# A change to a kernel

A Trainium2 kernel in Tile. Each change is traced through the code before it is run; then its result is given, and at the end why.

## The inputs

From the reference program:

~~~python
D_MODEL = 1024
BATCH = 1
SEQ = 256
DEPTH = 1
GRID_W = 64
CTX_LEN = 256
RET_HEADS = 8
RET_QK_DIM = 128
RET_V_DIM = 256
RET_QK = RET_HEADS * RET_QK_DIM
RET_V = RET_HEADS * RET_V_DIM
RET_CHUNK = 128
ROPE_BASE = 10000.0
CONV_DIM = D_MODEL
CONV_WIDTH = 31
N_BRANCHES = 2
N_GROUPS = 4
EXPERTS_PER_GROUP = 8
N_EXPERTS = N_GROUPS * EXPERTS_PER_GROUP
EXPERT_TOP_K = 2
EXPERT_FF = 512
LN_EPS = 1e-5
ALPHA = (2.0 * DEPTH) ** 0.25
BETA = (8.0 * DEPTH) ** -0.25
Q_OFF = 0
K_OFF = Q_OFF + RET_QK
V_OFF = K_OFF + RET_QK
G_OFF = V_OFF + RET_V
GLU_OFF = G_OFF + RET_V
GATE_OFF = GLU_OFF + 2 * CONV_DIM
IN_COLS = GATE_OFF + N_BRANCHES * D_MODEL
DEPTH_2 = 2
N_MIXERS = 2
RMS_EPS = 1e-6
GMLP_EXPAND = 2
GMLP_WIDTH = GMLP_EXPAND * D_MODEL
GMLP_CHUNK = 128
GMLP_GROUPS = 8
GMLP_GROUP_WIDTH = GMLP_WIDTH // GMLP_GROUPS
HEAD_DIM = 64
HEADS_PER_GROUP = D_MODEL // HEAD_DIM
DILATED_GROUPS = ((128, 1), (512, 4), (2048, 16))
N_DIL_GROUPS = len(DILATED_GROUPS)
def setup_inputs(seed=0):
    out = dict(first_inputs(seed))
    for name, value in second_inputs(seed + 1).items():
        if name != "x":
            out[name + "_2"] = value
    return out
def setup_inputs(seed=0):
    import zlib
    import numpy as np
    out = dict(_drawn_inputs(seed))
    spreads = {}
    factors = {'b_ada': 5.249,
     'b_in': 8.0,
     'conv_dw_b': 8.0,
     'conv_ln_g': 26.051,
     'conv_ln_b': 49.476,
     'b_conv_out': 32.61,
     'b_mix_out': 21.913,
     'b_router_grp': 22.998,
     'b_router_exp': 28.041,
     'a_ln_b_2': 5.443,
     'ret_decay_fwd': 3.601,
     'ret_decay_bwd': 3.572,
     'ln1_b': 2.957,
     'ln2_b': 3.235}
    for name, (base, spread) in spreads.items():
        noise = np.random.default_rng([zlib.crc32(name.encode()), seed]).standard_normal(out[name].shape)
        drawn = base * np.exp(spread * noise) if base else spread * noise
        out[name] = __import__('jax').numpy.asarray(drawn.astype(out[name].dtype))
    for name, factor in factors.items():
        out[name] = (out[name] * factor).astype(out[name].dtype)
    return out
~~~

## The kernel

This version passes the check below. Parts that the changes do not touch are left out, as marked.

~~~python
from contextlib import ExitStack
import numpy as np
import concourse.bass as bass
import concourse.tile as tile
from concourse import mybir
from concourse.bass import ds
from concourse._compat import with_exitstack
F32 = mybir.dt.float32
F32R = mybir.dt.float32r
BF = mybir.dt.bfloat16
I32 = mybir.dt.int32
U32 = mybir.dt.uint32
AF = mybir.ActivationFunctionType
OP = mybir.AluOpType
AX = mybir.AxisListType
PSUM = bass.MemoryType.PSUM
# ... lines 17 to 20 left out
RMS_EPS = 1e-6
RET_SCALE = 128.0 ** -0.5
NE = 32
# ... lines 24 to 41 left out
CA = {}
_n = 0
for _name, _cols in (("ident", 128), ("iota", 64), ("upper", 128)):
# ... lines 45 to 59 left out
def _order():
# ... lines 61 to 70 left out
    o += [("gate", m) for m in range(8)]
# ... lines 72 to 89 left out
def tile_block(ctx: ExitStack, tc: tile.TileContext, W, pk, rows, ca, cb, cc, xc, x, cv, dec, wr, wst, bst, out):
    nc = tc.nc
    V, G, A, T = nc.vector, nc.gpsimd, nc.scalar, nc.tensor
    base = ctx.enter_context(tc.tile_pool(name="base", bufs=1))
    ring = ctx.enter_context(tc.tile_pool(name="ring", bufs=RING))
    small = ctx.enter_context(tc.tile_pool(name="small", bufs=3))
# ... lines 96 to 109 left out
    def wtile(*key, cuts=1):
        t = ring.tile([128, 2048], F32, name="w", tag="w")
        n = 2048 // cuts
        for i in range(cuts):
            fetch(t[:, i * n:(i + 1) * n], W[AT[key]][:, i * n:(i + 1) * n])
        return t
    pkt = base.tile([128, PK_COLS - PK_EARLY], F32)
    cat = base.tile([128, CA["upper"]], F32)
    ident = cat[:, CA["ident"]:CA["ident"] + 128]
    iota = cat[:, CA["iota"]:CA["iota"] + 64]
    mhalf = base.tile([128, 2], F32)
# ... lines 121 to 126 left out
    def rstd_of(var, eps, n):
        e = small.tile([128, 2], F32, name="var_e")
        ve = V.tensor_scalar(e[:, :n], var, eps, None, op0=OP.add)
        r = small.tile([128, 2], F32, name="rstd")
# ... lines 131 to 133 left out
    parts, high, low, hold = [], [], [], []
    def after(ins):
        return tc.issue_after(ins.ins) if ins else ExitStack()
    def two_tiles(pool, bufs):
        return lambda: (pool.tile([128, 1024], F32R, name=n, bufs=bufs) for n in ("h_w", "l_w"))
    def split(src, idle=False, ha=None, la=None):
        h, l = parts[-1]()
        with after(ha):
            high[:] = [A.copy(h, src)]
        with after(pows[0] if idle else hold.pop() if hold else la):
            low[:] = [(G if idle else V).tensor_tensor(l, src, h.bitcast(F32), op=OP.subtract)]
        return h, l
    def mm3(ps, sh, sl, mh, ml, start, stop):
        T.matmul(ps, sh, mh, start=start, stop=False)
        T.matmul(ps, sh, ml, start=False, stop=False)
        return T.matmul(ps, sl, mh, start=False, stop=stop)
    def product_by_tokens(po, name, nt, yh, yl):
        for i in range(nt):
            w = wtile(name, i)
            sp = [split(w[:, q * 1024:(q + 1) * 1024]) for q in range(2)]
            for q, b in ((0, 0), (0, 1), (1, 0), (1, 1)) if i < nt - 1 else ((0, 0), (1, 0), (0, 1), (1, 1)):
# ... lines 155 to 157 left out
                for n in range(2):
                    ns = slice(n * 512, (n + 1) * 512)
                    mm3(po[b][n], yh[:, c, sl], yl[:, c, sl], wh[:, ns], wl[:, ns], c == 0, c == 2 * nt - 1)
    def layer_norm_stats(r, width=1024):
        n = width // 512
        st = small.tile([128, 4, 6], F32, name="bst")
        for i in range(n):
            V.bn_stats(st[:, i, :], r[:, i * 512:(i + 1) * 512])
        mv = small.tile([128, 2], F32, name="mv")
# ... lines 167 to 169 left out
    ps1 = ps1_cm.enter_context(tc.tile_pool(name="ps1", bufs=1, space=PSUM, reuse_waits="tile"))
# ... lines 171 to 183 left out
    A.activation(cs[:, :, 0:2], cvt, AF.Silu)
    mod = base.tile([128, 48, 2], F32)
    def ada(nb, name="mm", bufs=4):
        ps = ps1.tile([128, 512], F32, name=name, bufs=bufs)
        for half in range(2):
            w = wtile("ada", nb, half, cuts=KN["CUT"][nb] if half else 1)
            for g in range(4):
                T.matmul(ps[32 * g:32 * g + 32, :], cs[:, 4 * half + g, :], w[:, g * 512:(g + 1) * 512],
                         start=half == 0, stop=half == 1, tile_position=(0, 32 * g))
# ... lines 193 to 196 left out
        A.copy(ev, ps)
        pt = ps1.tile([128, 4, 128], F32, name="tr")
        for m in range(4):
            T.transpose(pt[:, m, :], ev[:, m * 128:(m + 1) * 128], ident)
        sl = slice(4 * nb, 4 * nb + 4)
        V.tensor_reduce(mod[:, sl, :], pt.rearrange("p m (g r) -> p m r g", g=4)[:, :, 0:2, :], axis=AX.X, op=OP.add)
        V.scalar_tensor_tensor(mod[:, sl, :], mod[:, sl, :], 1.0 if nb in (2, 3) else 0.0,
                               pvs("b_ada", 4, 4 * nb)[:, :, None].to_broadcast([128, 4, 2]), op0=OP.add, op1=OP.add)
    def ada_t(n):
        w = wtile("adat", n)
        done = low[0]
        if evac[0]:
            done, evac[0] = evac[0], None
        for i in range(2):
            wi = w[:, i * 1024:(i + 1) * 1024]
            c = 16 + 2 * n + i
            with after(done):
                done = V.tensor_tensor_reduce(wi, wi, srow, 1.0, 0.0, op0=OP.mult, op1=OP.add, accum_out=mod[:, c, 0:1])
        hold.append(done)
    def modulate(half, xt, j):
        for k in range(4):
# ... lines 218 to 222 left out
            if j:
                A.activation(t, src, AF.Identity, scale=sc_, bias=sh_)
            else:
                V.tensor_scalar(t, src, sc_, sh_, op0=OP.mult, op1=OP.add)
            A.activation(uh[half][:, k, sl], src, AF.Identity, scale=sc_, bias=sh_)
            V.tensor_tensor(ul[half][:, k, sl], t, uh[half][:, k, sl].bitcast(F32), op=OP.subtract)
# ... lines 229 to 234 left out
    for name, n, bufs in ORDER:
# ... lines 236 to 242 left out
    for half in range(2):
# ... lines 244 to 250 left out
        for k in range(4):
            sc_ = mod[:, 8 + 4 * half + k, 0:1]
            h = uh[half][:, k, 256:512]
            with after(high[0] if half else None):
                A.activation(h, xt[:, k, :], AF.Copy, scale=sc_)
            V.scalar_tensor_tensor(ul[half][:, k, 256:512], xt[:, k, :], sc_, h.bitcast(F32), op0=OP.mult,
                                   op1=OP.subtract)
# ... lines 258 to 275 left out
    def conv_step(n):
        with after(low[0] if n < 1000 else None):
# ... lines 278 to 295 left out
    ws, pss = [], []
    for m in range(NX):
# ... lines 298 to 302 left out
        ws.append(w)
# ... lines 304 to 306 left out
    for half in range(2):
        modulate(half, xts[half], 0)
    bsh = s0.tile([128, NX, 2], F32)
    for m in range(NX):
        psh = ps1.tile([128, 2, 128], F32, name="o")
        wv = ws[m].rearrange("p (i c n) -> p i c n", i=2, c=8)
        for c in range(8):
            g = c % 4
            T.matmul(psh[32 * g:32 * g + 32], mod[:, c, 0:1].to_broadcast([128, 32]), wv[:, :, c, :], start=c < 4,
                     stop=c >= 4, tile_position=(0, 32 * g))
        ev = s0.tile([128, 512], F32, name="ada_ev", bufs=2)
        A.copy(ev[:, 0:256], psh.rearrange("p i n -> p (i n)"))
        pt = ps1.tile([128, 2, 128], F32, name="tr")
        for i in range(2):
            T.transpose(pt[:, i, :], ev[:, i * 128:(i + 1) * 128], ident)
        V.tensor_reduce(bsh[:, m, :], pt.rearrange("p m (g r) -> p m r g", g=4)[:, :, 0, :], axis=AX.X, op=OP.add)
# ... lines 323 to 338 left out
    A.activation(le, le, AF.Exp, scale=-1.0)
    V.tensor_scalar(ls, le, 2.0, None, op0=OP.add)
    V.reciprocal(ls, ls)
    V.tensor_tensor(le, le, ls, op=OP.mult)
    V.tensor_tensor(ls, le, le, op=OP.mult)
    V.memset(lp, 1.0 / 23.0)
    for k in range(21, 0, -2):
        V.tensor_tensor(lp, lp, ls, op=OP.mult)
        V.tensor_scalar(lp, lp, 1.0 / k, None, op0=OP.add)
    V.tensor_tensor(le, le, lp, op=OP.mult)
    V.tensor_scalar(lx, lx, 0.0, None, op0=OP.min)
    V.scalar_tensor_tensor(lg, le, -2.0, lx, op0=OP.mult, op1=OP.add)
    def ret_qk(r, hook):
        qk = sr.tile([128, 4, 256], F32, name="qk")
        kc = sr.tile([128, 2, 256], F32, name="kc")
        for i in range(2):
            w = wtile("qk", r, i)
            for a in range(2):
# ... lines 357 to 365 left out
                if hook and 2 * i + a == 1:
                    hook()
        return qk, kc
    def ret_rope(r, qk, kc):
# ... lines 370 to 375 left out
        V.tensor_tensor(qk, qk, cosb, op=OP.mult)
        with after(evac[0]):
            V.tensor_tensor(qk, qk, sw, op=OP.add)
    def ret_v(r, bv, hook):
        v = sr.tile([128, 4, 512], F32, name="v")
        pss = [ps1.tile([128, 512], F32, name="mm", bufs=4) for _ in range(4)]
        for half in range(2):
            w = wtile("v", r, half)
            for q in range(2):
# ... lines 385 to 389 left out
                for cq, tb in sorted(order, key=lambda o: o[1]) if half and q else order:
                    c = 4 * half + 2 * q + cq
                    ns, sl = slice(cq * 512, (cq + 1) * 512), slice(tb * 128, (tb + 1) * 128)
                    mm3(pss[tb], uh[half][:, c % 4, sl], ul[half][:, c % 4, sl], wh[:, ns], wl[:, ns], c == 0, c == 7)
                if 2 * half + q == KN["HQ"][r > 0]:
                    hook()
# ... lines 396 to 398 left out
    def ret_decay(hd):
        e1 = sr.tile([128, 768], F32, name="e1")
        e2 = sr.tile([128, 768], F32, name="e2")
        A.activation(e1, cbs("ef", 768), AF.Exp, scale=lg[:, hd:hd + 1])
        A.activation(e2, cbs("eb", 768), AF.Exp, scale=lg[:, 8 + hd:9 + hd])
# ... lines 404 to 419 left out
        V.scalar_tensor_tensor(P, pS, RET_SCALE, M, op0=OP.mult, op1=OP.mult)
        return P
    def ret_out(hd, P, v):
# ... lines 423 to 428 left out
        st = small.tile([128, 2, 6], F32, name="hst")
        mv = small.tile([128, 2, 2], F32, name="hmv")
# ... lines 431 to 435 left out
        nb = small.tile([128, 2], F32, name="nb")
        V.scalar_tensor_tensor(nb, mv[:, :, 0], -1.0, rs, op0=OP.mult, op1=OP.mult)
        for ib in range(2):
            A.activation(nrm[:, ib, :], po[:, ib, :], AF.Identity, scale=rs[:, ib:ib + 1], bias=nb[:, ib:ib + 1])
        return nrm
    def ret_gated(a, nrm, gs, rh, rl):
        pt = ps1.tile([128, 2, 256], F32, name="tr")
        for vc in range(2):
            for ib in range(2):
                T.transpose(pt[:, vc, ib * 128:(ib + 1) * 128], nrm[:, ib, vc * 128:(vc + 1) * 128], ident)
# ... lines 446 to 448 left out
        A.copy(rh[:, sl, :], rt)
        V.tensor_tensor(rl[:, sl, :], rt, rh[:, sl, :].bitcast(F32), op=OP.subtract)
    def ret_gate(r, i, gs):
        w = wtile("g", r, i)
        for a in range(2):
# ... lines 454 to 457 left out
            A.activation(gs[:, 2 * i + a, :], ps, AF.Silu, bias=pv("b_g", 4 * r + 2 * i + a))
            yield
    evac = [None]
    def ret_project(r, rh, rl, hook=None):
        for i in range(2):
            w = wtile("ro", r, i)
            for q in range(2):
                wh, wl = split(w[:, q * 1024:(q + 1) * 1024])
                conv_step(0)
                if hook and i and q:
                    hook()
# ... lines 469 to 473 left out
                ysl = ya[:, 4 * i + 2 * q:4 * i + 2 * q + 2, :]
                if r == 0:
                    evac[:] = [V.tensor_copy(ysl, ps)]
                else:
                    evac[:] = [V.tensor_tensor(ysl, ysl, ps, op=OP.add)]
    srow = row(s0, "c")
    A.activation(srow, srow, AF.Silu)
    for r in range(4):
# ... lines 482 to 493 left out
        gate = (x for i in range(2) for x in ret_gate(r, i, gs))
        next(gate)
        n0 = ret_out(2 * r, P[0], v)
        P.append(ret_scores(1, qk, kc, M[1]))
        for _ in range(KN["NG"][r]):
            next(gate)
        ret_gated(0, n0, gs, rh, rl)
        n1 = ret_out(2 * r + 1, P[1], v)
        for _ in gate:
# ... lines 503 to 505 left out
    def first_gate():
        if not first:
            first.append(wtile("gate", 0))
# ... lines 509 to 531 left out
    keep = ctx.enter_context(tc.tile_pool(name="keep", bufs=1, side="right", reuse_waits="tile"))
    mk_cm = ExitStack()
    mk = mk_cm.enter_context(tc.tile_pool(name="mk", bufs=1, side="right", reuse_waits="tile"))
    late_cm = ExitStack()
    late = late_cm.enter_context(tc.tile_pool(name="late", bufs=1, side="right", reuse_waits="tile"))
    m1 = s1_cm.enter_context(tc.tile_pool(name="m1", bufs=1, reuse_waits="tile"))
    gtf = mk.tile([128, 1024], F32)
# ... lines 539 to 568 left out
    def router():
        for half in range(2):
# ... lines 571 to 583 left out
        for c in range(8):
            A.activation(rT[:, c, :], rT[:, c, :], AF.Identity, scale=ALPHA, bias=gb_[:, c:c + 1])
    def conv_norm():
        for b in range(2):
            st = small.tile([128, 4, 6], F32, name="bst")
            for i in range(2):
                pt = ps1.tile([128, 512], F32, name="mm", bufs=4)
                for k in range(4):
                    T.transpose(pt[:, k * 128:(k + 1) * 128], cacc[:, 4 * i + k, b * 128:(b + 1) * 128], ident)
                V.bn_stats(st[:, i, :], pt)
                A.copy(cz[:, b, i * 512:(i + 1) * 512], pt)
            mv = small.tile([128, 2], F32, name="mv")
            V.bn_aggr(mv, st[:, :2, :])
            rs = rstd_of(mv[:, 1:2], LN_EPS, 1)
            V.tensor_scalar(cz[:, b, :], cz[:, b, :], mv[:, 0:1], rs[:, 0:1], op0=OP.subtract, op1=OP.mult)
# ... lines 599 to 601 left out
        for m in range(8):
            if m in (2, 4, 6):
                yield
            pt = ps1.tile([128, 256], F32, name=("tr", "o")[m % 2])
            for b in range(2):
                T.transpose(pt[:, b * 128:(b + 1) * 128], cz[:, b, m * 128:(m + 1) * 128], ident)
            t = cz[:, :, m * 128:(m + 1) * 128]
            A.activation(t, pt.rearrange("p (b n) -> p b n", b=2), AF.Silu, scale=pv("cln_g", m), bias=pv("cln_b", m))
            h = zh[:, m, :].rearrange("p (b n) -> p b n", b=2)
            A.copy(h, t)
            V.tensor_tensor(zs[0][:, m, :].rearrange("p (b n) -> p b n", b=2), t, h.bitcast(F32), op=OP.subtract)
    tiles = [keep.tile([128, 2048], F32, name="w", tag="acc")]
    fetch(tiles[0], W[AT["moe", 0]])
# ... lines 615 to 617 left out
    def moe_tiles(n):
        while len(tiles) < n:
            pool, tag, bufs = SLOTS[(len(tiles) - 1) % len(SLOTS)]
            t = (pool or ring3).tile([128, 2048], F32, name="w", tag=tag, bufs=bufs)
            fetch(t, W[AT["moe", len(tiles)]])
            tiles.append(t)
# ... lines 624 to 628 left out
    for m in range(8):
        if m:
            w = wtile("gate", m)
# ... lines 632 to 636 left out
        for i in range(2):
# ... lines 638 to 642 left out
            A.activation(g[:, i, :], ps, AF.Tanh, scale=0.5, bias=hb[:, 2 * m + i:2 * m + i + 1])
# ... lines 644 to 651 left out
    ys = []
    for mp in range(4):
        for j in range(2):
# ... lines 655 to 660 left out
            if m % 4 == 0:
                pool, tag = ((mk, "cz"), (m1, "ga"))[m // 4]
                ys.append(pool.tile([128, 4, 2, 256], F32R, name="y", tag=tag))
            yl, yh = ys[m // 4][:, m % 4, 0, :], ys[m // 4][:, m % 4, 1, :]
# ... lines 665 to 669 left out
            A.copy(yh, t)
            V.tensor_tensor(yl, t, yh.bitcast(F32), op=OP.subtract)
# ... lines 672 to 674 left out
    hn = m1.tile([128, 2, 1024], F32, name="hn", tag="gb")
    pl = ps1.tile([128, 2, 512], F32, name="S")
    st = [small.tile([128, 4, 6], F32, name="bst") for _ in range(2)]
    for mp in range(4):
        pt = ps1.tile([128, 2, 256], F32, name=("tr", "o")[mp % 2])
        for j in range(2):
# ... lines 681 to 683 left out
            for c in range(8):
                mm3(ps, wh[:, c * 128:(c + 1) * 128], wl[:, c * 128:(c + 1) * 128],
                    ys[c // 4][:, c % 4, 1, :], ys[c // 4][:, c % 4, 0, :], c == 0, c == 7)
            V.scalar_tensor_tensor(rT[:, m, :], ps, gh[:, m:m + 1], rT[:, m, :], op0=OP.mult, op1=OP.add)
            for b in range(2):
                r = rT[:, m, b * 128:(b + 1) * 128]
                T.matmul(pl[:, b, 0:40], r, wrt[:, m, :], start=m == 0, stop=m == 7)
                done = T.transpose(pt[:, b, j * 128:(j + 1) * 128], r, ident)
        for b in range(2):
            V.bn_stats(st[b][:, mp, :], pt[:, b, :])
        A.copy(hn[:, :, mp * 256:(mp + 1) * 256], pt)
    mv = small.tile([128, 2, 2], F32, name="mv2")
# ... lines 696 to 698 left out
    nm = small.tile([128, 2], F32, name="nm")
    for b in range(2):
        with after(pows[1]):
            V.scalar_tensor_tensor(L[:, b, :], cs_, mv[:, b, 0:1], pl[:, b, 0:40], op0=OP.mult, op1=OP.add)
    first = V.scalar_tensor_tensor(nm, mv[:, :, 0], -1.0, rs, op0=OP.mult, op1=OP.mult)
    for b in range(2):
        with after(first):
            V.scalar_tensor_tensor(L[:, b, :], L[:, b, :], rs[:, b:b + 1], rb, op0=OP.mult, op1=OP.add)
    def spread(psum, name, cols, last=None, **kw):
        ps = psum.tile([128, 512], F32, name=name, **kw)
        with after(last):
            for k in range(4):
                T.matmul(ps[:, k * 128:(k + 1) * 128], cols[:, k:k + 1].to_broadcast([128, 128]), ident, start=True, stop=True)
        return ps
    for n in range(2):
        lead = A.copy(gtf[:, n * 512:(n + 1) * 512], spread(ps1, "mm", mod[:, 40 + 4 * n:44 + 4 * n, 0], done, bufs=4))
    for b in range(2):
        with after(lead):
            A.activation(hn[:, b, :], hn[:, b, :], AF.Identity, scale=rs[:, b:b + 1], bias=nm[:, b:b + 1])
    ps1_cm.close()
    late_cm.close()
    parts.pop()
    ring3_cm = ExitStack()
    ring3 = ring3_cm.enter_context(tc.tile_pool(name="ring3", bufs=RING3, reuse_waits="tile"))
    p2 = ExitStack()
    ps2 = p2.enter_context(tc.tile_pool(name="ps2", bufs=1, space=PSUM, reuse_waits="tile"))
    m2 = p2.enter_context(tc.tile_pool(name="m2", bufs=2, side="right", reuse_waits="tile"))
    def sm(shape, name, dt=F32):
        return m2.tile(shape, dt, name=name, bufs=1)
    prw = sm([128, 3, 2, NE], "prw")
    rbf = sm([128, 2, NE], "rbf", BF)
    pp = ps2.tile([128, 3, NE], F32, name="sc", bufs=2)
    mg, ig = sm([128, 2, 8], "mg"), sm([128, 2, 8], "ig", U32)
    m8, i8 = sm([128, 2, 8], "m8"), sm([128, 2, 8], "i8", U32)
    f = sm([128, 2, 8], "f")
    pen, lm = sm([128, 2, 4], "pen"), sm([128, 2, 4, 8], "lm")
    e0 = sm([128, 2, NE], "e0")
    eg = sm([128, 2, 4], "eg")
    lm2 = lm.rearrange("p b g k -> p b (g k)")
    iob = iota[:, None, 0:NE].to_broadcast([128, 2, NE])
    def fb(i, n):
        return f[:, :, i:i + 1].to_broadcast([128, 2, n])
    an = []
    for b in range(2):
        an.append(V.max(mg[:, b, :], L[:, b, 0:8]))
        an.append(V.max_index(ig[:, b, :], mg[:, b, :], L[:, b, 0:8]))
    an.append(V.tensor_copy(f[:, :, 0:1], ig[:, :, 0:1]))
    V.tensor_tensor(pen, iota[:, None, 0:4].to_broadcast([128, 2, 4]), fb(0, 4), op=OP.not_equal)
    V.scalar_tensor_tensor(lm, pen[:, :, :, None].to_broadcast([128, 2, 4, 8]), -3e38,
                           L[:, :, 8:40].rearrange("p b (g k) -> p b g k", g=4), op0=OP.mult, op1=OP.add)
    for b in range(2):
        V.max(m8[:, b, :], lm2[:, b, :])
        an.append(V.max_index(i8[:, b, :], m8[:, b, :], lm2[:, b, :]))
    an.append(V.tensor_copy(f[:, :, 1:3], i8[:, :, 0:2]))
    for name, i in (("ln1_g", KN["SP"][0]), ("ln1_b", KN["SP"][1])):
        with after(an[i]):
            V.tensor_scalar(ab[name], pvs(name, 8), ALPHA, None, op0=OP.mult)
    e1 = lm2
    V.tensor_tensor(e0, iob, fb(1, NE), op=OP.is_equal)
    V.tensor_tensor(e1, iob, fb(2, NE), op=OP.is_equal)
    V.tensor_tensor(rbf, e0, e1, op=OP.add)
    T.matmul(pp[:, 0, :], ub, rbf[:, 0, :], start=True, stop=True)
    T.matmul(pp[:, 1, :], onb, rbf[:, 0, :], start=True, stop=False)
    T.matmul(pp[:, 1, :], ub, rbf[:, 1, :], start=False, stop=True)
    G.tensor_copy(prw[:, 1], rbf)
    V.tensor_copy(prw[:, 0], pp[:, 0:2, :])
    cnt, cnti = sm([128, 1], "cnt"), sm([128, 1], "cnti", I32)
    over = sm([128, 3], "over")
    def combine_weights():
        V.tensor_scalar(f[:, :, 3:4], mg[:, :, 0:1], -1.0, None, op0=OP.mult)
        V.tensor_tensor(f[:, :, 5:6], m8[:, :, 1:2], m8[:, :, 0:1], op=OP.subtract)
        for b in range(2):
            A.activation(eg[:, b, :], L[:, b, 0:4], AF.Exp, bias=f[:, b, 3:4], accum_out=f[:, b, 4:5])
        A.activation(f[:, :, 5:6], f[:, :, 5:6], AF.Exp)
        V.scalar_tensor_tensor(f[:, :, 6:7], f[:, :, 5:6], 1.0, f[:, :, 4:5], op0=OP.add, op1=OP.mult)
        V.reciprocal(f[:, :, 6:7], f[:, :, 6:7])
        V.tensor_tensor(f[:, :, 7:8], f[:, :, 6:7], f[:, :, 5:6], op=OP.mult)
        V.tensor_tensor(e0, e0, fb(6, NE), op=OP.mult)
        V.tensor_tensor(e1, e1, fb(7, NE), op=OP.mult)
        V.tensor_tensor(prw[:, 2], e0, e1, op=OP.add)
        T.matmul(pp[:, 2, :], onb, rbf[:, 0, :], start=True, stop=False)
        T.matmul(pp[:, 2, :], onb, rbf[:, 1, :], start=False, stop=True)
        V.tensor_reduce(cnt, pp[:, 2, :], axis=AX.X, op=OP.max)
        for k in range(3):
# ... lines 783 to 808 stand in the diff
                    A.activation(xg[:, m, :], pg[k], AF.Identity, scale=fA[:, m:m + 1], bias=fB[:, m:m + 1])
# ... lines 810 to 873 stand in the diff
    V.tensor_tensor(sg, pvs("npre", 8), sg, op=OP.mult)
    V.tensor_tensor(sb, pvs("npre", 8), sb, op=OP.mult)
    def start():
        acc.append(keep.tile([128, 2, 1024], F32, name="acc", tag="acc"))
        for name, other, op in (("ln1_g", hn, OP.mult), ("ln1_b", acc[0], OP.add)):
            for n in range(2):
                ns = slice(n * 512, (n + 1) * 512)
                ps = spread(ps2, "y%d" % n, ab[name][:, 4 * n:4 * n + 4])
# ... lines 882 to 890 stand in the diff
            fetch_row(t[:, i, :], n)
        return t
    gb2 = two_rows("ln2_g", "ln2_b")
    g2, b2 = gb2[:, 0, :], gb2[:, 1, :]
    av = [wtile("av", i // 2, i % 2) for i in range(4)]
    st = small.tile([128, 4, 6], F32, name="bst")
    def stats(last=None):
        for i in range(2):
            for b in range(2):
                with after(None if i else last):
                    V.bn_stats(st[:, 2 * b + i, :], acc[0][:, b, i * 512:(i + 1) * 512])
    stats(adds[-3])
    def bridge(n, *cols):
        for c in cols:
            for _ in range(n):
                T.matmul(idle[0:c.shape[-1], 0:256], c, gtf[:, 0:256], start=True, stop=True)
    idle = ps2.tile([128, 512], F32, name="gate")
    bridge(KN["BR"][0], acc[0][:, 1, 0:8], acc[0][:, 0, 1000:1008], acc[0][:, 1, 1000:1008])
    nr = nc.values_load(cnti[0:1, 0:1], min_val=0, max_val=3)
    with tc.If(nr > 0):
        V.tensor_scalar(prw[:, 0], prw[:, 0], float(CAP), None, op0=OP.subtract)
        with tc.For_i(0, nr, 1) as _:
            with tc.For_i(0, 16, 1) as p:
                def load(k):
# ... lines 915 to 922 stand in the diff
                V.tensor_scalar(prw[:, 0, :, NE - 2:NE], old[:, 0, :, 0:2], float(CAP), None, op0=OP.subtract)
        stats()
    mv = small.tile([128, 2, 2], F32, name="mv2")
    for b in range(2):
        V.bn_aggr(mv[:, b, :], st[:, 2 * b:2 * b + 2, :])
    rs = rstd_of(mv[:, :, 1], LN_EPS, 2)
    idle = ps2.tile([128, 512], F32, name="up")
    bridge(KN["BR"][1], st.rearrange("p a b -> p (a b)"), mv.rearrange("p a b -> p (a b)"), rs)
    for b in range(2):
        r = acc[0][:, b, :]
        V.tensor_scalar(r, r, mv[:, b, 0:1], rs[:, b:b + 1], op0=OP.subtract, op1=OP.mult)
    p2.close()
    mk_cm.close()
    ring3_cm.close()
    s1_cm.close()
    xs = acc[0]
    parts.append(two_tiles(ctx.enter_context(tc.tile_pool(name="hl", bufs=1, reuse_waits="tile")), 5))
    def by_class(ap):
        return ap.rearrange("p (k c) -> p c k", c=4)
    def classes(ap):
        return ap.rearrange("p (c k) -> p c k", c=4)
    def features(pool, psum, banks, scale, bias=None):
        xh = pool.tile([128, 8, 256], F32R, name="xh")
        xl = pool.tile([128, 8, 256], F32R, name="xl")
        acts = []
        def chunk(m, last=None):
            name, bufs = banks[m % len(banks)]
            pt = psum.tile([128, 256], F32, name=name, bufs=bufs)
            with after(last):
                for b in range(2):
                    T.transpose(pt[:, b * 128:(b + 1) * 128], xs[:, b, m * 128:(m + 1) * 128], ident)
            g = scale[:, m:m + 1]
            if bias is None:
                A.activation(classes(xh[:, m, :]), by_class(pt), AF.Copy, scale=g)
                return V.scalar_tensor_tensor(classes(xl[:, m, :]), by_class(pt), g, classes(xh[:, m, :].bitcast(F32)),
                                              op0=OP.mult, op1=OP.subtract)
            t = pool.tile([128, 256], F32, name="ft", bufs=2)
            acts.append(A.activation(xh[:, m, :], pt, AF.Identity, scale=g, bias=bias[:, m:m + 1]))
            V.tensor_scalar(t, pt, g, bias[:, m:m + 1], op0=OP.mult, op1=OP.add)
            return V.tensor_tensor(xl[:, m, :], t, xh[:, m, :].bitcast(F32), op=OP.subtract)
        return xh, xl, chunk, acts
    def rms_scales(pool, psum, bufs, permute=False):
        rt = pool.tile([128, 2], F32, name="rt")
        for b in range(2):
            scr = pool.tile([128, 1024], F32, name="xn", tag="xn", bufs=2)
            A.activation(scr, xs[:, b, :], AF.Square, accum_out=rt[:, b:b + 1])
        V.tensor_scalar(rt, rt, 1.0 / D, RMS_EPS, op0=OP.mult, op1=OP.add)
        root = G.tensor_tensor(rt, rt, mhalf, op=OP.pow)
        rf = pool.tile([128, 256], F32, name="rf")
        def along(last):
            ps = psum.tile([128, 256], F32, name="mm", bufs=bufs)
            with after(last):
                for b in range(2):
                    T.matmul(ps[:, b * 128:(b + 1) * 128], rt[:, b:b + 1].to_broadcast([128, 128]), ident,
                             start=True, stop=True)
            if permute:
                A.copy(classes(rf), by_class(ps))
            else:
                A.copy(rf, ps)
        def back(last):
            ps = psum.tile([128, 256], F32, name="mm", bufs=bufs)
            with after(last):
                for b in range(2):
                    T.transpose(ps[:, b * 128:(b + 1) * 128], rf[:, b * 128:(b + 1) * 128], ident)
            A.copy(rt, ps[:, 0:256:128])
        return rt, rf, root, along, back
    def chunk3(ps, wh, wl, xh, xl):
        for c in range(8):
            done = mm3(ps, wh[:, c * 128:(c + 1) * 128], wl[:, c * 128:(c + 1) * 128], xh[:, c, :], xl[:, c, :],
                       c == 0, c == 7)
        return done
    def post_norm(pool, psums, npost, store=False):
        ys, rs, ss = [], [], small.tile([128, 2, 2], F32, name="ss")
        ns = [slice(n * 512, (n + 1) * 512) for n in range(2)]
        for b in range(2):
            ys.append(pool.tile([128, 1024], F32, name="y", tag="xn", bufs=2))
            for n in range(2):
                scr = pool.tile([128, 512], F32, name="scr")
                sq = A.activation(scr, psums[b][n], AF.Square, scale=D ** -0.5, accum_out=ss[:, b, n:n + 1])
        done = None
        for what, b, n in STORE if store else KEEP:
            with after(done):
                if what == "y":
                    done = V.tensor_tensor(ys[b][:, ns[n]], psums[b][n], npost[:, ns[n]], op=OP.mult)
                elif what == "e":
                    done = V.tensor_scalar(ss[:, b, 0:1], ss[:, b, 0:1], ss[:, b, 1:2], RMS_EPS, op0=OP.add, op1=OP.add)
                elif what == "x":
                    done = V.scalar_tensor_tensor(xs[:, b, ns[n]], ys[b][:, ns[n]], rs[b], xs[:, b, ns[n]],
                                                  op0=OP.mult, op1=OP.add)
            if what == "e":
                rs.append(small.tile([128, 2], F32, name="rstd")[:, 0:1])
                G.tensor_tensor(rs[b], ss[:, b, 0:1], mhalf[:, 0:1], op=OP.pow)
            if store and what == "x":
                nc.sync.dma_start(out[b * 128:(b + 1) * 128, ns[n]], xs[:, b, ns[n]])
# ... lines 1017 to 1019 left out
    m3 = p3.enter_context(tc.tile_pool(name="m3", bufs=1, reuse_waits="tile"))
# ... lines 1021 to 1023 left out
    lead = acts[0]
    va = m3.tile([128, 2, 2048], F32)
    for nb in range(4):
        pss = [ps3.tile([128, 512], F32, name="mm", bufs=4) for _ in range(2)]
        for half in range(2):
            w = av[2 * nb + half] if 2 * nb + half < 4 else wtile("av", nb, half)
            for q in range(2):
                wh, wl = split(w[:, q * 1024:(q + 1) * 1024], idle=nb == half == 0, ha=lead if 4 * nb + 2 * half + q >= 3 else None)
                for cq in range(2):
                    c = 4 * half + 2 * q + cq
                    ns = slice(cq * 512, (cq + 1) * 512)
                    if nb == 0 and 0 < c < 5:
                        chunk(c + 3, done)
                    for b in range(2):
                        sl = slice(b * 128, (b + 1) * 128)
                        done = mm3(pss[b], xh[:, c, sl], xl[:, c, sl], wh[:, ns], wl[:, ns], c == 0, c == 7)
# ... lines 1040 to 1044 left out
        if nb == 2:
            along(done)
        for b in range(2):
            A.activation(va[:, b, nb * 512:(nb + 1) * 512], pss[b], AF.Gelu, scale=rt[:, b:b + 1])
    wsm = m3.tile([128, 8, 128], F32)
    fetch(wsm, wst)
    G.affine_select(wsm, wsm, pattern=[[0, 8], [1, 128]], compare_op=OP.is_ge, fill=0.0, base=0,
# ... lines 1052 to 1055 left out
    def v_norm():
        for i in range(2):
            alg = row(m3, "alg%d" % i)
            alb = row(m3, "alb%d" % i)
            for k in range(2):
                for b in range(2):
# ... lines 1062 to 1064 left out
                    with tc.issue_after(low[0].ins):
                        if k:
                            V.scalar_tensor_tensor(t, t, rs[:, 0:1], alb, op0=OP.mult, op1=OP.add)
                        else:
                            V.scalar_tensor_tensor(t, t, mv[:, 0:1], alg, op0=OP.subtract, op1=OP.mult)
    norm = v_norm()
    ug = m3.tile([128, 16, 256], F32)
    for k in range(2):
        for j in range(8):
# ... lines 1074 to 1084 left out
            else:
                z = m3.tile([128, 2, 256], F32, name="z", bufs=2)
                V.tensor_tensor(z, ps, rb2, op=OP.mult)
                A.activation(z, z, AF.Silu)
                V.tensor_tensor(usl, usl, z, op=OP.mult)
    yh = m3.tile([128, 16, 256], F32R)
    yl = m3.tile([128, 16, 256], F32R)
    for c in range(16):
# ... lines 1093 to 1100 left out
        A.copy(yh[:, c, :], tf)
        V.tensor_tensor(yl[:, c, :], tf, yh[:, c, :].bitcast(F32), op=OP.subtract)
    np0 = row(m3, "npost0")
    po = [[ps3.tile([128, 512], F32, name="po%d%d" % (b, n)) for n in range(2)] for b in range(2)]
    product_by_tokens(po, "aout", 8, yh, yl)
# ... lines 1106 to 1108 left out
    m4 = p4.enter_context(tc.tile_pool(name="m4", bufs=1, reuse_waits="tile"))
# ... lines 1110 to 1126 left out
    def project_qkv(qd, g):
        raw = m4.tile([128, 4, 256], F32, name="raw", tag="xn", bufs=2)
        for i in range(2):
            w = wtile("b", qd, g, i) if qd + g else early[i]
            ps = pq.tile([128, 2, 256], F32, name="mm", bufs=3)
            for a in range(2):
# ... lines 1133 to 1135 left out
                done = chunk3(ps[:, a, :], wh, wl, xh, xl)
            A.copy(raw[:, 2 * i:2 * i + 2, :], ps)
            step()
            if first and i:
                back(done)
            elif first:
                along(done)
# ... lines 1143 to 1148 left out
        V.tensor_tensor(raw, raw, cosb, op=OP.mult)
        qks[qd, g] = m4.tile([128, 4, 256], F32, name="qk", bufs=6)
        V.tensor_tensor(qks[qd, g], raw, sw, op=OP.add)
# ... lines 1152 to 1154 left out
        for b in range(2):
            sl = slice(b * 128, (b + 1) * 128)
            for c in range(8):
                wh, wl = hls[c // 4]
                ns = slice((c % 4) * 256, (c % 4) * 256 + 256)
                mm3(pv_[:, b, :], xh[:, c, sl], xl[:, c, sl], wh[:, ns], wl[:, ns], c == 0, c == 7)
        step()
        vt = m4.tile([128, 2, 256], F32, name="vt%d" % min(g, 1), bufs=2)
        if g == 0:
            for b in range(2):
                A.activation(vt[:, b, :], pv_[:, b, :], AF.Copy, scale=rt[:, b:b + 1])
# ... lines 1166 to 1171 left out
    def project_z(qd):
# ... lines 1173 to 1179 left out
        A.activation(zts[qd], zts[qd], AF.Silu)
    def scores(qd, hp, ib):
        pS = [pq.tile([128, 512], F32, name="s", bufs=2)[:, 0:384] for _ in range(2)]
        for g, c in ((0, 0), (1, 0), (1, 1), (2, 0), (2, 1)):
            for a in range(2):
                q, k = (qks[qd, g][64 * a:64 * a + 64, i + hp, :] for i in (0, 2))
                if g:
                    cl = slice(64 * (2 * ib + c), 64 * (2 * ib + c) + 64)
                    T.matmul(pS[a][64 * c:64 * c + 64, 192 + 64 * g:256 + 64 * g], q[:, cl], k[:, cl], start=True,
                             stop=True, tile_position=(64 * a, 64 * c))
                else:
                    T.matmul(pS[a][:, 0:256], q[:, ib * 128:(ib + 1) * 128], k, start=True, stop=True,
                             tile_position=(64 * a, 0))
        es = []
        for a in range(2):
            e = m4.tile([128, 384], F32, name="e", bufs=4)
            mx = small.tile([128, 2], F32, name="mx")
            V.tensor_tensor_reduce(e, pS[a], masks[ib], -0.125, -NEG, op0=OP.add, op1=OP.min, accum_out=mx[:, 0:1])
            A.activation(e, e, AF.Exp, scale=-1.0, bias=mx[:, 0:1], accum_out=mx[:, 1:2])
# ... lines 1199 to 1202 left out
    def turn(e, pt, ib):
        pp = pq.tile([128, 3, 128], F32, name="pT", bufs=2)
        for j in range(3):
            T.transpose(pp[:, j, :], e[:, j * 128:(j + 1) * 128], ident)
        (V.tensor_copy if ib else A.copy)(pt[:, :, ib * 128:(ib + 1) * 128], pp)
    def attention(qd):
        yh = m4.tile([128, 2, 256], F32R, name="yh", bufs=2)
        yl = m4.tile([128, 2, 256], F32R, name="yl", bufs=2)
        def out(hp, pts):
            po = pq.tile([128, 256], F32, name="o")
            for kb in range(6):
                for a in range(2):
                    vs = slice(64 * (2 * hp + a), 64 * (2 * hp + a) + 64)
                    os_ = slice(64 * a, 64 * a + 64)
                    if kb < 2:
                        T.matmul(po[os_, :], vts[qd, 0][:, kb, vs], pts[a][:, kb, :], start=kb == 0, stop=False,
                                 tile_position=(0, 64 * a))
                    else:
                        cl = slice(64 * kb - 128, 64 * kb - 64)
                        T.matmul(po[os_, cl], vts[qd, 1][:, kb // 2 - 1, kb % 2, vs], pts[a][:, 2, cl], start=False,
                                 stop=kb == 5, tile_position=(0, 64 * a))
            t = m4.tile([128, 256], F32, name="yt", bufs=2)
            V.tensor_tensor(by_class(t), classes(po), classes(zts[qd][:, hp, :]), op=OP.mult)
            A.copy(yh[:, hp, :], t)
            V.tensor_tensor(yl[:, hp, :], t, yh[:, hp, :].bitcast(F32), op=OP.subtract)
        pts, before = [], []
        for hp in range(2):
            for ib in range(2):
# ... lines 1231 to 1234 left out
                for b in before:
                    turn(*b)
# ... lines 1237 to 1241 left out
        for b in before:
            turn(*b)
# ... lines 1244 to 1248 left out
        for b in range(2):
            sl = slice(b * 128, (b + 1) * 128)
            for n in range(2):
                ns = slice(n * 512, (n + 1) * 512)
# ... lines 1253 to 1257 left out
                if end:
                    T.matmul(ps, ident, yo[:, b, ns], start=True, stop=False)
                    total.append(ps)
                for q in range(2):
                    mm3(ps, yh[:, q, sl], yl[:, q, sl], sp[q][0][:, ns], sp[q][1][:, ns], q == 0 and not end, q == 1)
                if qd == 0:
                    V.tensor_copy(yo[:, b, ns], ps)
                elif not end:
                    V.tensor_tensor(yo[:, b, ns], yo[:, b, ns], ps, op=OP.add)
# ... lines 1267 to 1281 left out
def _layout(i):
# ... lines 1283 to 1289 left out
    def stat(w, starts):
        a = kcn(w)
        return np.concatenate([a[:, :, s:s + 128].reshape(128, -1) for s in starts], axis=1)
# ... lines 1293 to 1303 left out
    for m in range(8):
        put(("glu", m), stat(w_in, [6144 + m * 128, 7168 + m * 128]))
        put(("gate", m), stat(w_in, [8192 + m * 128, 9216 + m * 128]))
# ... lines 1307 to 1342 left out
    def pairs(a, b):
        return np.stack([a, b], axis=2).reshape(128, -1)
    qb, kb = seg(0, 1024), seg(1024, 1024)
    parts = {
        "b_ada": cols(f["b_ada"][0]),
        "b_glu": pairs(seg(6144, 1024), seg(7168, 1024)),
        "b_qk": np.concatenate([qb.reshape(128, 4, 2), kb.reshape(128, 4, 2)], axis=2).reshape(128, 16),
# ... lines 1350 to 1361 left out
        "npre": np.concatenate([cols(f["norm_pre_2"][0]), cols(f["norm_pre_2"][1])], axis=1),
    }
    pk = np.concatenate([parts[n] for n in PK], axis=1)
# ... lines 1365 to 1375 left out
    cv = np.stack([f["c"][0].reshape(8, 128).T, f["c_ctx"].reshape(8, 128).T], axis=2)
    dec = np.concatenate([f["ret_decay_fwd"][0], f["ret_decay_bwd"][0]])[None, :]
    wr = kcn(np.concatenate([f["w_router_grp"][0], np.zeros((D, 4), np.float32), f["w_router_exp"][0]], axis=1))
# ... lines 1379 to 1382 left out
    ca = np.concatenate([np.eye(128), np.broadcast_to(np.arange(64.0), (128, 64)),
                         (p[:, None] < q[None, :]).astype(f32)], axis=1)
    t = np.arange(256)
    inv = (f32(10000.0) ** (-np.arange(32, dtype=f32) / f32(32))).astype(f32)
    ang = np.concatenate([(t // 64).astype(f32)[:, None] * inv, (t % 64).astype(f32)[:, None] * inv], axis=1)
    ang = np.concatenate([ang, ang], axis=1).T
# ... lines 1389 to 1391 left out
    jj = np.concatenate([i - j, i - j - 128], axis=1)
    ef = np.concatenate([np.maximum(ii - j, 0), 128 + ii - j, 256 + jj], axis=1)
    eb = np.concatenate([np.maximum(j - ii, 0), 128 + j - ii, 256 - jj], axis=1)
    cb = np.concatenate([np.cos(ang), sgn * np.sin(ang), (ii >= j).astype(f32), (j >= ii).astype(f32), ef, eb], axis=1)
# ... lines 1396 to 1407 left out
    cc = np.concatenate([np.cos(ang2), sgn2 * np.sin(ang2)] + masks, axis=1)
# ... lines 1409 to 1422 left out
~~~

## The check

Each version is built for the chip and then run in the instruction-level simulator with its race detector on. The run must end, and the outputs must be finite and agree with the reference within bounds. A version can fail by a data race, a semaphore race, a deadlock, NaN or inf, wrong values, a read of memory that it has not written, or a refusal by the build. The simulator fills memory that was never written with NaN and refuses most reads of bytes that still belong to an earlier tile. Tile gives a tile its slot at its first write; tiles of one tag take their slots in the order in which the code first writes them, while other ready work may be reordered; a deadlock over slots is found when the kernel is built.

## Change 1, to the kernel above

~~~diff
--- before.py
+++ after.py
@@ -783,26 +783,27 @@
             V.tensor_scalar(over[:, k:k + 1], cnt, float(CAP * (k + 1)), None, op0=OP.is_gt)
         V.tensor_reduce(cnt, over, axis=AX.X, op=OP.add)
         V.tensor_copy(cnti, cnt)
-    def experts(load, e0, hook=None, base=None):
-        gt = m2.tile([128, 2, 128], F32, name="gt", bufs=1)
-        wt = m2.tile([128, 2, 128], F32, name="wt", bufs=1)
-        def choose(t, k):
+    class Pair:
+        def __init__(self, load, e0):
+            self.load, self.e0 = load, e0
+            self.gt = m2.tile([128, 2, 128], F32, name="gt", bufs=1)
+            self.choose(self.gt, 1)
+        def choose(self, t, k):
             for b in range(2):
                 for j in range(2):
-                    e = e0 + j
+                    e = self.e0 + j
                     low[:] = [V.tensor_scalar(t[:, b, 64 * j:64 * j + 64], iota, prw[:, 0, b, e:e + 1],
                                               prw[:, k, b, e:e + 1], op0=OP.is_equal, op1=OP.mult)]
-        choose(gt, 1)
-        xg = m2.tile([128, 8, 128], F32, name="xg", bufs=1)
-        pgu = []
-        def gather(i):
-            cuts = 2 if hook else 1
+        def gather(self, i, cuts=1):
+            if i == 0:
+                self.xg = m2.tile([128, 8, 128], F32, name="xg", bufs=1)
+            xg = self.xg
             pg = [ps2.tile([128, 4 // cuts, 128], F32, name="tr", bufs=2) for _ in range(cuts)]
             pg = [t[:, k, :] for t in pg for k in range(4 // cuts)]
             for k in range(4):
                 m = 4 * i + k
                 for b in range(2):
-                    T.matmul(pg[k], hn[:, b, m * 128:(m + 1) * 128], gt[:, b, :], start=b == 0, stop=b == 1)
+                    T.matmul(pg[k], hn[:, b, m * 128:(m + 1) * 128], self.gt[:, b, :], start=b == 0, stop=b == 1)
             for k in range(4):
                 m = 4 * i + k
                 if k % 2:
@@ -810,64 +811,61 @@
                 else:
                     low[:] = [V.tensor_scalar(xg[:, m, :], pg[k], fA[:, m:m + 1], fB[:, m:m + 1], op0=OP.mult,
                                               op1=OP.add)]
-        def products(half):
-            w = [[load(4 * half + 2 * u + j) for j in range(2)] for u in range(2)]
-            for u in range(2):
-                for k in range(4):
-                    c = 4 * half + k
-                    for j in range(2):
-                        done = T.matmul(pgu[u][64 * j:64 * j + 64, :], xg[:, c, 64 * j:64 * j + 64],
-                                        w[u][j][:, k * 512:(k + 1) * 512], start=c == 0, stop=c == 7,
-                                        tile_position=(0, 64 * j))
+        def products(self, half, u):
+            if half == u == 0:
+                self.pgu = [ps2.tile([128, 512], F32, name=n) for n in ("gate", "up")]
+            if u == 0:
+                self.w = [[self.load(4 * half + 2 * v + j) for j in range(2)] for v in range(2)]
+            for k in range(4):
+                c = 4 * half + k
+                for j in range(2):
+                    done = T.matmul(self.pgu[u][64 * j:64 * j + 64, :], self.xg[:, c, 64 * j:64 * j + 64],
+                                    self.w[u][j][:, k * 512:(k + 1) * 512], start=c == 0, stop=c == 7,
+                                    tile_position=(0, 64 * j))
             return done
-        gather(0)
-        if hook:
-            pgu.extend(ps2.tile([128, 512], F32, name=n) for n in ("gate", "up"))
-            lead = low[0]
-            done = products(0)
-            with after(lead):
-                hook()
-            with after(done):
-                gather(1)
-        else:
-            gather(1)
-        choose(wt, 2)
-        pw = ps2.tile([128, 2, 128], F32, name="tr", bufs=2)
-        for b in range(2):
-            T.transpose(pw[:, b, :], wt[:, b, :], ident)
-        wT = m2.tile([128, 2, 128], F32, name="wT", bufs=1)
-        V.tensor_copy(wT, pw)
-        if not hook:
-            pgu.extend(ps2.tile([128, 512], F32, name=n) for n in ("gate", "up"))
-            products(0)
-        products(1)
-        if base:
-            base()
-        h = m2.tile([128, 512], F32, name="h", tag="h", bufs=3)
-        A.activation(h, pgu[0], AF.Silu)
-        V.tensor_tensor(h, h, pgu[1], op=OP.mult)
-        ph = ps2.tile([128, 4, 128], F32, name="tr", bufs=2)
-        for k in range(4):
-            T.transpose(ph[:, k, :], h[:, k * 128:(k + 1) * 128], ident)
-        hT = m2.tile([128, 4, 128], F32, name="hT", tag="h", bufs=3)
-        A.copy(hT, ph)
-        py = [ps2.tile([128, 512], F32, name="y%d" % n) for n in range(2)]
-        for half in range(2):
-            w = [load(8 + 2 * half + j) for j in range(2)]
-            for n in range(2):
-                for k in range(2):
-                    c = 2 * half + k
-                    for j in range(2):
-                        o = k * 1024 + n * 512
-                        T.matmul(py[n][64 * j:64 * j + 64, :], hT[:, c, 64 * j:64 * j + 64], w[j][:, o:o + 512],
-                                 start=c == 0, stop=c == 3, tile_position=(0, 64 * j))
-        for n in range(2):
+        def weights(self):
+            wt = m2.tile([128, 2, 128], F32, name="wt", bufs=1)
+            self.choose(wt, 2)
+            pw = ps2.tile([128, 2, 128], F32, name="tr", bufs=2)
+            for b in range(2):
+                T.transpose(pw[:, b, :], wt[:, b, :], ident)
+            self.ws = m2.tile([128, 1], F32, name="ws", bufs=1)
+            V.tensor_reduce(self.ws, pw.rearrange("p b t -> p (b t)"), axis=AX.X, op=OP.add)
+            self.gT = m2.tile([128, 2, 128], F32R, name="gT", bufs=1)
+            V.tensor_scalar(self.gT, pw, 0.0, None, op0=OP.is_gt)
+        def act(self):
+            self.h = m2.tile([128, 512], F32, name="h", tag="h", bufs=3)
+            A.activation(self.h, self.pgu[0], AF.Silu)
+            V.tensor_tensor(self.h, self.h, self.pgu[1], op=OP.mult)
+        def turn(self):
+            ph = ps2.tile([128, 4, 128], F32, name="tr", bufs=2)
+            for k in range(4):
+                done = T.transpose(ph[:, k, :], self.h[:, k * 128:(k + 1) * 128], ident)
+            self.hT = m2.tile([128, 4, 128], F32, name="hT", tag="h", bufs=3)
+            A.copy(self.hT, ph)
+            return done
+        def down(self):
+            self.py = [ps2.tile([128, 512], F32, name="y%d" % n) for n in range(2)]
+            for half in range(2):
+                w = [self.load(8 + 2 * half + j) for j in range(2)]
+                for n in range(2):
+                    for k in range(2):
+                        c = 2 * half + k
+                        for j in range(2):
+                            o = k * 1024 + n * 512
+                            T.matmul(self.py[n][64 * j:64 * j + 64, :], self.hT[:, c, 64 * j:64 * j + 64],
+                                     w[j][:, o:o + 512], start=c == 0, stop=c == 3, tile_position=(0, 64 * j))
+        def combine(self, n):
             ns = slice(n * 512, (n + 1) * 512)
-            ys = m2.tile([128, 512], F32, name="ys", tag="h", bufs=3)
-            V.tensor_tensor(ys, py[n], gtf[:, ns], op=OP.mult)
+            py = self.py[n]
+            V.tensor_tensor(py, py, gtf[:, ns], op=OP.mult)
+            yh, yl = (m2.tile([128, 512], F32R, name=k, tag="h", bufs=3) for k in ("ysh", "ysl"))
+            A.activation(yh, py, AF.Copy, scale=self.ws)
+            V.scalar_tensor_tensor(yl, py, self.ws, yh.bitcast(F32), op0=OP.mult, op1=OP.subtract)
             for b in range(2):
                 pc = ps2.tile([128, 512], F32, name="sc", bufs=2)
-                T.matmul(pc, wT[:, b, :], ys, start=True, stop=True)
+                T.matmul(pc, self.gT[:, b, :], yh, start=True, stop=False)
+                T.matmul(pc, self.gT[:, b, :], yl, start=False, stop=True)
                 adds.append(V.tensor_tensor(acc[0][:, b, ns], acc[0][:, b, ns], pc, op=OP.add))
     moe_tiles(len(SLOTS))
     sg, sb = pvs("ln2_g", 8), pvs("ln2_b", 8)
@@ -882,9 +880,45 @@
                 for b in range(2):
                     V.tensor_tensor(acc[0][:, b, ns], other[:, b, ns], ps, op=op)
     acc, adds = [], []
+    last_pair, pair = None, Pair(lambda k: tiles[k], 0)
     for p in range(16):
         moe_tiles(12 * p + 12)
-        experts(tiles[12 * p:].__getitem__, 2 * p, *(() if p else (combine_weights, start)))
+        if p == 0:
+            pair.gather(0, 2)
+            lead = low[0]
+            pair.products(0, 0)
+            done = pair.products(0, 1)
+            with after(lead):
+                combine_weights()
+            with after(done):
+                pair.gather(1, 2)
+            pair.weights()
+        else:
+            pair.products(0, 0)
+            pair.products(0, 1)
+            last_pair.combine(0)
+        pair.products(1, 0)
+        if last_pair:
+            last_pair.combine(1)
+            pair.weights()
+        else:
+            start()
+        done = pair.products(1, 1)
+        pair.act()
+        if p < 15:
+            next_pair = Pair(lambda k, o=12 * p + 12: tiles[o + k], 2 * p + 2)
+            with after(done):
+                next_pair.gather(0)
+            done = pair.turn()
+            with after(done):
+                next_pair.gather(1)
+        else:
+            pair.turn()
+        pair.down()
+        if p == 15:
+            for n in range(2):
+                pair.combine(n)
+        last_pair, pair = pair, next_pair
     def two_rows(a, b):
         t = ring.tile([128, 2, 1024], F32, name="w", tag="w")
         for i, n in enumerate((a, b)):
@@ -915,8 +949,19 @@
                     t = ring3.tile([128, 2048], F32, name="w")
                     nc.sync.dma_start(t, W[ds(T_MOE + k + 12 * p, 1)].rearrange("a p n -> (a p) n"))
                     return t
-                experts(load, 0)
-                old = m2.tile([128, 3, 2, NE], F32, name="old", tag="wT", bufs=1)
+                pair = Pair(load, 0)
+                for i in range(2):
+                    pair.gather(i)
+                pair.weights()
+                for half in range(2):
+                    for u in range(2):
+                        pair.products(half, u)
+                pair.act()
+                pair.turn()
+                pair.down()
+                for n in range(2):
+                    pair.combine(n)
+                old = m2.tile([128, 3, 2, NE], F32, name="old", tag="gT", bufs=1)
                 V.tensor_copy(old, prw)
                 V.tensor_copy(prw[:, :, :, 0:NE - 2], old[:, :, :, 2:NE])
                 V.tensor_copy(prw[:, 1:3, :, NE - 2:NE], old[:, 1:3, :, 0:2])
~~~

### Trace

1. Diff inventory.
- Hunk 1: `experts` becomes class `Pair`, with methods `choose`, `gather`, `products`, `weights`, `act`, `turn`, `down`, `combine`. SBUF: `gt`, `xg`, `wt`, new `ws` [128,1], and `gT` (F32R) in place of `wT`. Tag `h` (3 bufs) now holds `h`, `hT`, `ysh`, `ysl`. PSUM tags are `tr`, `gate`, `up`, `y0`, `y1`, `sc`.
- Hunk 2: the 16-pair loop is software-pipelined. Pair p's combine runs inside trip p+1, and pair p+1's gather runs before pair p's `down`.
- Hunk 3: the overflow loop calls the methods in sequence; `old` moves to tag `gT`.

2. New algebra. `wt[:, b, :]` is tokens by slots, holding (iota == rank) times weight. After the transposes, `pw` is slots by tokens. Does each slot row hold at most one nonzero? Rank comes from `ub` (strict upper) for half 0, and from `onb` plus `ub` for half 1, so ranks are unique within an expert. A token not routed there has weight 0 in `prw[:, 2]`. The row sum is therefore that slot's weight, and `is_gt` 0.0 gives its indicator. Weights are a positive exponential over positive sums. An empty slot gives `ws` = 0 and a zero `gT` row, and its `py` is finite because `xg` is just `fB` there. indicator x (py x gate x ws) equals the old product.

3. Precision. `yh` is the F32R copy of `py*ws`, and `yl` is the remainder by `scalar_tensor_tensor`. The two matmuls, start on `yh` and stop on `yl`, add both into `pc`. The stationary operand is 0 or 1, so rounding it costs nothing. This is the same high/low form as `split` and `mm3`.

4. Operand legality. `V.tensor_tensor(py, py, gtf[:, ns])` has one PSUM input, one SBUF input and a 4-byte PSUM output. The Trainium skill allows VectorE 4-byte writes to PSUM and at most one PSUM tensor input. `scalar_tensor_tensor(yl, py, self.ws, yh...)` also has one PSUM tensor, and its pointer scalar does not count. `AF.Copy` with a [128,1] scale already stands in `A.activation(h, xt[:, k, :], AF.Copy, scale=sc_)`. Both operands of the `pc` matmuls are F32R. `tensor_reduce` takes 256 columns into [128,1], like `cnt`.

5. PSUM budget. `sc` 2, `tr` 2, `gate`, `up`, `y0`, `y1` come to 8 banks. No new tag appears. With `cuts=2` each `tr` tile is half a bank of data, and gather(0) uses both slots, as the old hooked case did.

6. One-slot buffers across the pipeline. Could pair p+1 overwrite something pair p still needs?
- `gt`: pair 1's constructor writes it in trip 0 after `pair.gather(1, 2)`. In trip 7, pair 8's constructor follows pair 7's gather(1) from trip 6.
- `xg`: next `gather(0)` is issued after `products(1, 1)`, the last reader.
- `ws`, `gT`: pair 0 writes them in trip 0. In trip 1, `last_pair.combine(0)` and `combine(1)` come before `pair.weights()`. In trip 15 pair 14 is combined first, then weights for 15, then pair 15's own combine. Each reader precedes the next writer.
- `gate`/`up`: `act` of p reads both before `products(0, 0)` of p+1 writes.
- `y0`/`y1`: down(p) comes after combine(0) and combine(1) of p-1 in the code.

7. Tag `h`, three slots. Order of first writes from trip 0: h0, hT0, then in trip 1 ysh, ysl, ysh, ysl, h1, hT1. h0 takes slot 0, hT0 slot 1, ysh slot 2. ysl needs h0 released, which `turn` of trip 0 does. The second ysh waits for hT0 (released by down) or an earlier ys release. h1 waits for the `pc` matmuls of combine, which need `yh`, `yl`, `gT`, `sc` and acc adds. Every wait points to work written earlier, so no cycle appears.

8. Tag `tr`, two slots. Per middle trip: pw, next gather(0), ph, next gather(1). gather(1) needs gather(0)'s bank, freed by its evacuations; ph needs pw's bank, freed by the `ws` and `gT` writes. The `after` edges (gather(0) after products(1,1), gather(1) after the last transpose of turn) run the same way as the code order.

9. Does `start()` run too early? `acc` uses tag `acc` of `keep`, the slot of `tiles[0]`. That tile is `load(0)`, read only by `products(0, 0)`, which is already issued. Its `y0`/`y1` spreads precede down(0). `acc[0]` exists before the first combine, in trip 1.

10. Weights. `products(0, 0)` loads 0-3, `products(1, 0)` loads 4-7, and down loads 8-11. Pair 8 has o = 96, bound as a default argument, and `moe_tiles(108)` runs at the start of trip 8. Read order over tiles is unchanged, so slot recycling is unchanged. `SLOTS` itself is left out, but no tile is read earlier or later relative to its neighbours in the ring.

11. Names and ordering handles. `lead = low[0]` after gather(0) is the last VectorE evacuation, so `combine_weights` still follows it. `products` and `turn` return `done`. At p = 15 `next_pair` is still bound from trip 14. `adds[-3]` remains n=0, b=1, because combine appends n0b0, n0b1, n1b0, n1b1. `pp` (tag `sc`) finishes inside `combine_weights`, long before pair 0's `pc`.

12. Weights before their data? `pair.weights()` in trip 0 follows `combine_weights`, which writes `prw[:, 2]`. Pair 0's constructor reads only `prw[:, 0]` and `prw[:, 1]`, written by the `V.tensor_copy` and `G.tensor_copy` before it.

13. Overflow loop. gather 0, 1, weights, four products, act, turn, down and two combines keep all readers of `gT` ahead of `old`, which is 768 bytes in a 1024-byte slot. Each half loads four `ring3` tiles, as `products` did before.

14. SBUF growth is only `ws`, a few padded bytes; `gT` equals `wT` in size. Pool totals are not printed.

15. Weighing. The riskiest new access is the single-slot `gT`/`ws` shared between consecutive pairs; `last_pair.combine(1)` standing before `pair.weights()` closes it. The in-place PSUM scaling is legal and tracked by Tile. No fault emerged; leftover doubt is unseen space and builder rules. The forecast is a pass.

Verdict before the run: it passes the check (chance of passing: 84 in 100).

### Result

The version passed the check.

## Why change 1 passed

A near version was refused by the build:

~~~text
ValueError: Not enough space for pool "m1" with 72 kb per partition, max_allocated=0 in MemoryType.SB. There was 71.90625 kb per partition left
  Pool allocated at kernel.py:537
  line 1465, in kernel: tile_block(tc, *args, o)
~~~

From that version to this one:

~~~diff
--- before.py
+++ after.py
@@ -830,5 +830,5 @@
             for b in range(2):
                 T.transpose(pw[:, b, :], wt[:, b, :], ident)
-            self.ws = small.tile([128, 1], F32, name="ws")
+            self.ws = m2.tile([128, 1], F32, name="ws", bufs=1)
             V.tensor_reduce(self.ws, pw.rearrange("p b t -> p (b t)"), axis=AX.X, op=OP.add)
             self.gT = m2.tile([128, 2, 128], F32R, name="gT", bufs=1)
~~~

The tightest place is space. The change adds one small tile, and the near version held it as `small.tile([128, 1], F32, name="ws")`. `small` is opened with `bufs=3`, so the new name takes three slots. A [128, 1] F32 tile is 4 bytes per partition. The shortfall in the message is 72 - 71.90625 = 0.09375 kb, or 96 bytes, which is three slots of 32 bytes.

`small` stays open while `m1` is allocated, so `m1` had 71.90625 + 0.09375 = 72 kb without `ws`: an exact fit, nothing spare.

The line `self.ws = m2.tile([128, 1], F32, name="ws", bufs=1)` puts the tile in `m2`, one slot, in a pool opened with `side="right"` after `late_cm.close()`. `small` and `m1` keep the sizes they had in the passing kernel. The total for `m2` is not printed; the run shows it fits. The deciding rule, that a pool must fit into what the open pools leave, comes from the message.

One slot is enough for `ws` because `last_pair.combine(1)` is written before `pair.weights()`, so both readers precede the next writer.

On a chip. No chip run of this version is shown, and a pass in the simulator leaves that open.

The trace in hindsight. The forecast was right. Steps 6 and 7 closed the slot questions of the pipeline: `gT` and `ws` by the order of `combine` and `weights`, tag `h` by waits that point only backwards. Step 14 correctly has `ws` as the only growth, but leaves its pool out of account: it rested on totals that are not printed, and the choice of `m2` over `small` is what left `m1` the 72 kb it asks for.

Step 1 is false in its labels: "Hunk 2: the 16-pair loop" is the third of four printed hunks, since the class spans the first two, and its "Hunk 3" is the fourth.

The result settles the doubt of step 15 about "unseen space and builder rules" for this build, and the `SLOTS` contents that step 10 could not see.

To carry over. When a change adds even a 4-byte tile, check which pool takes it, that pool's `bufs`, and which later pools are allocated while it is open: here 96 bytes in `small` were enough to keep `m1` from fitting.
